# A change to a kernel

A Trainium2 kernel in Tile. Each change is traced through the code before it is run; then its result is given, and at the end why.

## The inputs

From the reference program:

~~~python
D_MODEL = 1024
BATCH = 1
SEQ = 2048
DEPTH = 1
DEC_BATCH = 8
DEC_SEQ = 1
PAST_LEN = 8192
PAGE_SIZE = 128
MIX_WIDTH = D_MODEL
DN_HEADS = 4
DN_DK = 128
DN_DV = 128
DN_QK = DN_HEADS * DN_DK
DN_V = DN_HEADS * DN_DV
CONV_CH = 2 * DN_QK + DN_V
CONV_W = 4
DN_CHUNK = 64
AT_HEADS = 8
AT_HEAD_DIM = 64
AT_WIDTH = AT_HEADS * AT_HEAD_DIM
BRANCHES = ((128, 1), (512, 4), (2048, 16))
WINDOW = 2048
D_FF = 4 * D_MODEL
IN_SIZES = (CONV_CH, DN_V, DN_HEADS, DN_HEADS, 3 * AT_WIDTH)
IN_DIM = CONV_CH + DN_V + 2 * DN_HEADS + 3 * AT_WIDTH
EPS = 1e-6
kernel_name = 'hymba_gdn_dilated_alibi_step'
_drawn_inputs = setup_inputs
def setup_inputs(seed: int = 0) -> dict:
    key = jax.random.key(seed)
    ks = jax.random.split(key, 18)
    f32 = jnp.float32
    nrm = jax.random.normal
    buf = min(WINDOW, PAST_LEN)
    dt = jnp.exp(jax.random.uniform(ks[10], (DEPTH, DN_HEADS), f32, minval=np.log(1e-3), maxval=np.log(1e-1)))
    return {
        'x_prompt': nrm(ks[0], (BATCH, SEQ, D_MODEL), f32),
        'x_sample': nrm(ks[1], (DEC_BATCH, DEC_SEQ, D_MODEL), f32),
        'state_conv': nrm(ks[2], (DEPTH, DEC_BATCH, CONV_W - 1, CONV_CH), f32),
        'state_ssm': 0.05 * nrm(ks[3], (DEPTH, DEC_BATCH, DN_HEADS, DN_DK, DN_DV), f32),
        'cache_win_k': nrm(ks[4], (DEPTH, DEC_BATCH, buf, AT_HEADS, AT_HEAD_DIM), f32),
        'cache_win_v': nrm(ks[5], (DEPTH, DEC_BATCH, buf, AT_HEADS, AT_HEAD_DIM), f32),
        'ln_mix': 1.0 + 0.02 * nrm(ks[6], (DEPTH, D_MODEL), f32),
        'w_in': nrm(ks[7], (DEPTH, D_MODEL, IN_DIM), f32) * D_MODEL ** -0.5,
        'dn_conv_w': nrm(ks[8], (DEPTH, CONV_W, CONV_CH), f32) * CONV_W ** -0.5,
        'dn_a_log': jnp.log(jax.random.uniform(ks[9], (DEPTH, DN_HEADS), f32, minval=1.0, maxval=16.0)),
        'dn_dt_bias': dt + jnp.log(-jnp.expm1(-dt)),
        'dn_norm': 1.0 + 0.02 * nrm(ks[11], (DEPTH, DN_DV), f32),
        'w_out': nrm(ks[12], (DEPTH, MIX_WIDTH, D_MODEL), f32) * MIX_WIDTH ** -0.5,
        'ln_ffn': 1.0 + 0.02 * nrm(ks[13], (DEPTH, D_MODEL), f32),
        'w_ffn_up': nrm(ks[14], (DEPTH, D_MODEL, D_FF), f32) * D_MODEL ** -0.5,
        'w_ffn_down': nrm(ks[15], (DEPTH, D_FF, D_MODEL), f32) * D_FF ** -0.5,
        'ln_final': 1.0 + 0.02 * nrm(ks[16], (D_MODEL,), f32),
    }
def setup_inputs(seed=0):
    import zlib
    import numpy as np
    out = dict(_drawn_inputs(seed))
    spreads = {}
    factors = {'dn_norm': 6.396, 'ln_ffn': 3.18, 'ln_final': 2.859}
    for name, (base, spread) in spreads.items():
        noise = np.random.default_rng([zlib.crc32(name.encode()), seed]).standard_normal(out[name].shape)
        drawn = base * np.exp(spread * noise) if base else spread * noise
        out[name] = __import__('jax').numpy.asarray(drawn.astype(out[name].dtype))
    for name, factor in factors.items():
        out[name] = (out[name] * factor).astype(out[name].dtype)
    return out
~~~

## The kernel

This version passes the check below. Parts that the changes do not touch are left out, as marked.

~~~python
import math
from contextlib import ExitStack, contextmanager
import concourse.bass as bass
import concourse.tile as tile
from concourse import mybir
F32 = mybir.dt.float32
F32R = mybir.dt.float32r
I32 = mybir.dt.int32
AF = mybir.ActivationFunctionType
OP = mybir.AluOpType
AX = mybir.AxisListType
PSUM = bass.MemoryType.PSUM
DRAM = bass.MemoryType.DRAM
T = 2048
NB = 8
TT = T + NB
NORM1 = (((0, 256), (256, 256), (512, 512)), ((1024, 512), (1536, 384), (1920, 136)))
IN_PIECES = (((0, 512), (512, 512)), ((1024, 512), (1536, 260), (1796, 260)))
GROUPS = (((0, 512),), ((512, 512),), ((1024, 512),), ((1536, 260), (1796, 260)))
# ... lines 20 to 22 left out
NCH = T // 128
# ... lines 24 to 29 stand in the diff
        self.stage(0)
        tc.cur_priority = 0
        pool = lambda n, b, **k: ctx.enter_context(tc.tile_pool(name=n, bufs=b, **k))
# ... lines 33 to 36 left out
        self.dr = pool("dr", 1, space=DRAM)
# ... lines 38 to 43 stand in the diff
        self.lanes = {k: 1000 + i * 1000000 + n * 300000 for n, k in enumerate(("feed", "mixer", "dense"))}
    @contextmanager
    def lane(self, k):
        tc = self.tc
        old, tc.cur_priority = tc.cur_priority, self.lanes[k]
# ... lines 49 to 54 stand in the diff
        return self.psf.tile([128, 512], F32, name="fbank", tag="fbank")
    def bank(self):
        return self.psb.tile([128, 512], F32, name="bank", tag="bank")
    def consts(self):
        nc, I, cst = self.nc, self.I, self.cst
        self.ident = cst.tile([128, 128], F32, name="ident")
        nc.gpsimd.iota(self.ident, pattern=[[1, 128]], base=0, channel_multiplier=-1,
                       allow_small_or_imprecise_dtypes=True)
        self.triu = cst.tile([128, 128], F32, name="triu")
        nc.vector.tensor_scalar(self.triu, self.ident, 0.0, None, op0=OP.is_ge)
        nc.vector.tensor_scalar(self.ident, self.ident, 0.0, None, op0=OP.is_equal)
# ... lines 66 to 97 left out
        self.d_st = dr.tile([2, 4, T, 4], F32, name="d_st")
# ... lines 99 to 151 left out
    def split(self, hi, lo, x, eng):
        self.nc.scalar.activation(hi, x, AF.Copy)
        return eng.tensor_tensor(out=lo, in0=x, in1=hi, op=OP.subtract)
# ... lines 155 to 168 left out
    def dense(self, w, wo, hi, lo, off, n, p=None):
        nc = self.nc
        K = len(hi)
        whi, wlo = w
        p = p or self.psd.tile([128, 512], F32, name="dense", tag="dense")
# ... lines 174 to 181 stand in the diff
        base = 1024 * half
        rb = P.tile([128, HALF], F32, name="rb", bufs=2)
        for i, (c0, n) in enumerate(NORM1[half]):
# ... lines 185 to 205 left out
        self.nc.scalar.activation(hi, x, AF.Copy, scale=ln)
        self.nc.vector.scalar_tensor_tensor(lo, x, ln, hi, op0=OP.mult, op1=OP.subtract)
    def in_proj(self, half, hi, lo, rb):
        nc, P, I = self.nc, self.P, self.I
        self.rb, self.rb0 = rb, 1024 * half
        base = 1024 * half
        first = {"c": 0, "z": 12, "aq": 16, "ak": 20, "av": 24}
        order = [("c", j) for j in (4, 5, 6, 7, 8, 9, 10, 11, 0, 1, 2, 3)] + [("ba", 0)]
# ... lines 214 to 244 left out
        for c0, n in IN_PIECES[half]:
# ... lines 246 to 266 left out
    def scaled(self, out, p, c0, n, scale=1.0):
# ... lines 268 to 312 left out
        hi, lo = [P.tile([128, 512], F32, name="xs", bufs=2) for _ in range(2)]
# ... lines 314 to 364 left out
        cs = slice(8 * half, 8 * half + 8)
# ... lines 366 to 388 left out
        return self.D.tile([128, 4, 128], F32, name="dw", tag="dw", bufs=6)
    def dn_first(self, c):
        nc, D = self.nc, self.D
# ... lines 392 to 399 left out
        v3 = lambda a: a.rearrange("p (h t) -> p h t", h=4)
        nak = D.tile([128, 4, 512], F32, name="nak", bufs=2)
        nc.vector.tensor_tensor(out=r, in0=r, in1=bc(self.gc), op=OP.subtract)
# ... lines 403 to 418 stand in the diff
        nc.scalar.activation(nak[:, 2, :], pk, AF.Copy)
        ss = self.ssqk[:, c, :]
        nc.vector.tensor_reduce(ss, sq, axis=AX.X, op=OP.add)
# ... lines 422 to 425 left out
        nk = D.tile([128, 4], F32, name="dnk")
        nc.vector.tensor_tensor(out=nk, in0=ss[:, 4:8], in1=rs[:, 4:8], op=OP.mult)
        cc_ = self.cc[:, c, :]
        nc.vector.tensor_tensor(out=cc_, in0=rs[:, 4:8], in1=rs[:, 4:8], op=OP.mult)
# ... lines 430 to 450 stand in the diff
            d = self.d_blk[hc].rearrange("(c h b) (j i) -> c b j h i", c=8, h=4, j=32)[cc, b]
            nc.sync.dma_start(d, v3(nak[:, 0, :])[32 * b:32 * b + 32, :, 32 * b:32 * b + 32])
    def dn_blocks(self, half):
        nc, D = self.nc, self.D
# ... lines 455 to 460 left out
        for i in range(31, 0, -1):
# ... lines 462 to 464 left out
            nc.vector.tensor_tensor(out=u[:, 0:i, i:32], in0=u[:, 0:i, i:32], in1=t[:, 0:i, 0:32 - i],
                                    op=OP.subtract)
# ... lines 467 to 477 stand in the diff
        nc.sync.dma_start(x[:, 0:8], self.d_dn[0:8, :, c * 128:(c + 1) * 128].rearrange("j p t -> p j t"))
# ... lines 479 to 485 left out
        blk = lambda a, b: a[hc].rearrange("(c h b) (j i) -> c b j h i", c=8, h=4, j=32)[cc, b]
        for b in range(4):
            q = slice(32 * b, 32 * b + 32)
            nc.sync.dma_start(u[q, :, q], blk(self.d_u, b))
        for b in range(2):
            q = slice(32 * b, 32 * b + 32)
# ... lines 492 to 497 stand in the diff
            nc.tensor.matmul(p[32:64, h, 0:32], N[0:32, h, 32:64], ti[0:32, h, 0:32], start=True, stop=True,
                             tile_position=(0, 32))
            nc.tensor.matmul(pb[96:128, h, 0:32], N[64:96, h, 96:128], t2[64:96, h, :], start=True, stop=True,
# ... lines 501 to 506 stand in the diff
                             tile_position=(32, 0))
            nc.tensor.matmul(pb[64:96, h, 0:32], zt[96:128, h, 0:32], u[96:128, h, 96:128], start=True, stop=True,
                             tile_position=(96, 64))
            nc.tensor.matmul(p[32:64, h, 0:32], u[32:64, h, 32:64], zt[32:64, h, 0:32], start=True, stop=True,
                             tile_position=(32, 32))
# ... lines 512 to 528 stand in the diff
            pk, pq = self.bank(), self.bank()
            for h in range(4):
                nc.tensor.matmul(pk[:, hs[h]], x[:, 4 + h, :], S[:, h, :], start=True, stop=True)
# ... lines 532 to 537 left out
            for h in range(4):
                nc.scalar.activation(qs[:, h, :], pq[:, hs[h]], AF.Copy, scale=self.egc[:, c, h:h + 1])
            sd = self.wt()
            nc.gpsimd.tensor_tensor(out=sd, in0=S, in1=self.egl[:, c, :].unsqueeze(2).to_broadcast([128, 4, 128]),
# ... lines 542 to 547 stand in the diff
        x2 = self.wt()
        x1 = self.wt()
        nc.vector.tensor_tensor(out=x2, in0=v3(px), in1=self.c2[:, c, :].unsqueeze(2).to_broadcast([128, 4, 128]),
# ... lines 551 to 556 stand in the diff
        Sn = D.tile([128, 4, 128], F32, name="dS", bufs=2)
        if S is not None:
# ... lines 559 to 561 left out
        self.S = Sn
        po = self.bank()
# ... lines 564 to 577 left out
        nc.vector.tensor_scalar(ms, ms, EPS, None, op0=OP.add)
        rr = D.tile([128, 4], F32, name="drr")
# ... lines 580 to 585 stand in the diff
        mx = self.wt()
        nc.vector.scalar_tensor_tensor(mx, v3(pt), self.dnw, z, op0=OP.mult, op1=OP.mult)
        nc.sync.dma_start(self.d_mix[0:4, :, c * 128:(c + 1) * 128].rearrange("k p t -> p k t"), mx)
# ... lines 589 to 608 stand in the diff
        d = self.nd[:, 0]
# ... lines 610 to 617 left out
        self.nd2 = A.tile([128, 128], F32, name="nd2", bufs=1)
# ... lines 619 to 626 left out
# ... lines 627 to 715 stand in the diff
        for hh in range(2):
            s64 = slice(64 * hh, 64 * hh + 64)
# ... lines 718 to 720 left out
            for s in (s64, o64):
                nc.sync.dma_start(q[s], self.d_q[j, s64, t0:t1])
            nc.sync.dma_start(k[s64].bitcast(F32), self.d_kh[j, s64, 0:t1])
# ... lines 724 to 773 stand in the diff
        for b in range(2):
            s = A.tile([128, 4, 4], F32, name=f"al{b}")
            nc.sync.dma_start(s, self.d_st[b, j, t:t + 512].rearrange("(n p) f -> p n f", p=128))
            L.append(s)
        e = A.tile([128, 4, 6], F32, name="ae")
        w = A.tile([128, 4, 6], F32, name="aw")
        nm = A.tile([128, 4, 2], F32, name="anm")
        nc.vector.tensor_tensor(out=nm, in0=L[0][:, :, 0:2], in1=L[1][:, :, 0:2], op=OP.min)
        nc.vector.tensor_tensor(out=nm, in0=nm, in1=L[2][:, :, 0:2], op=OP.min)
        for b in range(3):
            nc.vector.tensor_tensor(out=e[:, :, 2 * b:2 * b + 2], in0=nm, in1=L[b][:, :, 0:2], op=OP.subtract)
        nc.scalar.activation(e, e, AF.Exp)
        for b in range(3):
            c = slice(2 * b, 2 * b + 2)
            nc.vector.tensor_tensor(out=w[:, :, c], in0=e[:, :, c], in1=L[b][:, :, 2:4], op=OP.mult)
        nc.vector.tensor_tensor(out=nm, in0=w[:, :, 0:2], in1=w[:, :, 2:4], op=OP.add)
        nc.vector.tensor_tensor(out=nm, in0=nm, in1=w[:, :, 4:6], op=OP.add)
        nc.vector.reciprocal(nm, nm)
        for b in range(3):
            c = slice(2 * b, 2 * b + 2)
            nc.vector.tensor_tensor(out=e[:, :, c], in0=e[:, :, c], in1=nm, op=OP.mult)
# ... lines 795 to 805 stand in the diff
            nc.vector.tensor_tensor(out=o[b], in0=p, in1=o[b], op=OP.mult)
            if b:
                nc.gpsimd.tensor_tensor(out=o[0], in0=o[0], in1=o[b], op=OP.add)
        nc.sync.dma_start(self.d_mix[4 + j, :, t:t + 512], o[0])
    def sample_dn(self):
        nc, S, I, O = self.nc, self.SP, self.I, self.O
# ... lines 812 to 816 left out
        for i in range(4):
# ... lines 818 to 820 left out
            if i:
                nc.vector.tensor_tensor(out=y, in0=y, in1=t, op=OP.add)
# ... lines 823 to 828 stand in the diff
        nc.vector.tensor_scalar(ss, p[:, 0:64], EPS, None, op0=OP.add)
# ... lines 830 to 842 left out
# ... lines 843 to 848 stand in the diff
            for h in range(4):
                nc.tensor.matmul(p[:, 2 * h:2 * h + 2], s0[:, h, :], kq[:, :, h, b], start=True, stop=True)
            nc.vector.tensor_copy(v0[:, b], p[:, 0:8].rearrange("p (h a) -> p h a", a=2))
        vn, o, t1 = tl([128, 8, 4], "svn"), tl([128, 8, 4], "so"), tl([128, 8, 4], "st1")
        yv = y[:, 8:12, :].rearrange("p h b -> p b h")
        nc.vector.tensor_tensor(out=t1, in0=v0[:, :, :, 0], in1=g, op=OP.mult)
        nc.vector.tensor_tensor(out=t1, in0=yv, in1=t1, op=OP.subtract)
# ... lines 856 to 867 stand in the diff
        nc.vector.tensor_scalar(ms, p[:, 0:32], 1.0 / 128, EPS, op0=OP.mult, op1=OP.add)
        self.rsqrt(rr, ms, t2)
        nc.vector.tensor_tensor(out=o, in0=o, in1=rr.rearrange("p (b h) -> p b h", b=8), op=OP.mult)
# ... lines 871 to 876 stand in the diff
        nc.vector.tensor_copy(vr, p[0:32, 0:128])
        nc.sync.dma_start(self.d_s[1].rearrange("(r d) -> r d", r=32), vr)
        for b in range(8):
            s0 = S.tile([128, 4, 128], F32, name="ss0", bufs=4)
# ... lines 881 to 889 left out
    def sample_attn(self):
        nc, S, I, O = self.nc, self.SP, self.I, self.O
# ... lines 892 to 897 stand in the diff
            nc.scalar.activation(rows[:, w, :], p[0:8, :], AF.Copy)
# ... lines 899 to 913 left out
        for br in range(3):
# ... lines 915 to 917 left out
        def rowsof(cache, b, br):
# ... lines 919 to 924 stand in the diff
                kt = S.tile([128, 512], F32, name="skt", bufs=8)
                nc.sync.dma_start(kt, rowsof(I["ck"], b, br))
                (nc.gpsimd if br else nc.vector).tensor_tensor(out=kt, in0=kt, in1=qb, op=OP.mult)
                nc.vector.tensor_reduce(sc[:, br, 8 * b:8 * b + 8], kt.rearrange("p (h d) -> p h d", h=8),
                                        axis=AX.X, op=OP.add)
        for br in range(3):
# ... lines 931 to 936 stand in the diff
# ... lines 937 to 944 left out
# ... lines 945 to 950 stand in the diff
        pT = tl([128, 3, 64], "apT")
        nc.vector.tensor_copy(pT, p[:, 0:192].rearrange("p (a b) -> p a b", a=3))
# ... lines 953 to 955 left out
        nc.vector.tensor_tensor(out=pr.rearrange("p (h d) -> p h d", h=8),
# ... lines 957 to 966 stand in the diff
                nc.sync.dma_start(vt, rowsof(I["cv"], b, br))
                dst = vt if br else acc
# ... lines 969 to 980 left out
        nc.vector.tensor_tensor(out=om, in0=p[:, 0:32].rearrange("p (j b) -> p j b", j=4), in1=om, op=OP.add)
# ... lines 982 to 990 stand in the diff
        hi, lo = [], []
# ... lines 992 to 1002 left out
        nc, I = self.nc, self.I
# ... lines 1004 to 1022 left out
        hi, lo = [self.stile() for _ in range(8)], [self.stile() for _ in range(8)]
# ... lines 1024 to 1047 left out
        nc, I, P = self.nc, self.I, self.P
# ... lines 1049 to 1051 left out
        for c0, n in GROUPS[g]:
# ... lines 1053 to 1061 left out
    def down(self, g, c, us, y):
        nc, I = self.nc, self.I
        g0 = GROUPS[g][0][0]
        hi, lo = [u[0] for u in us], [u[1] for u in us]
        ws = {}
        order = [(m, p) for m in range(8) for p in GROUPS[g]]
        if c == 7 and g == 3:
            order = [(m, p) for p in GROUPS[g] for m in range(8)]
        for m, (c0, n) in order:
# ... lines 1071 to 1074 left out
            with self.lane("feed"):
                nc.vector.tensor_tensor(out=y[m][:, s], in0=p[:, :n], in1=y[m][:, s], op=OP.add)
# ... lines 1077 to 1082 stand in the diff
            uu = {}
            for f in range(4):
                uu[f] = self.up(g, f, h2)
            for c in range(8):
# ... lines 1087 to 1092 stand in the diff
                    h2 = self.norm2(g + 1, yn)
                self.down(g, c, [uu[4 * c + k] for k in range(4)], y)
            if g < 3:
                self.final(g, y, *GROUPS[g][0])
            y = yn
    def copy_piece(self, i, ins):
        nc, I, O = self.nc, self.I, self.O
# ... lines 1100 to 1110 left out
def program(nc, tc, I, O):
    with ExitStack() as ctx:
        b = Build(nc, tc, ctx, I, O)
        nc.gpsimd.dma_start(O["s_conv2"], I["stc2"])
        with ExitStack() as left:
            b.W, b.ahead = left.enter_context(b.pool("W1", 3)), 3
            b.P = left.enter_context(b.pool("P1", 2))
            with b.pool("HA", side="right") as HA:
# ... lines 1119 to 1124 left out
                b.in_proj(0, hA, lA, rA)
# ... lines 1126 to 1150 stand in the diff
    x = np.concatenate([d["x_prompt"][0], d["x_sample"][:, 0]], axis=0)
# ... lines 1152 to 1155 left out
    ins = {"xT": c(x.T.reshape(8, 128, TT).transpose(1, 0, 2))}
# ... lines 1157 to 1168 left out
    st = d["state_conv"][0]
# ... lines 1170 to 1194 left out
    I = {k: nc.dram_tensor(k, v.shape, mybir.dt.from_np(v.dtype), kind="ExternalInput").ap() for k, v in arrays.items()}
# ... lines 1196 to 1200 left out
~~~

## The check

Each version is built for the chip and then run in the instruction-level simulator with its race detector on. The run must end, and the outputs must be finite and agree with the reference within bounds. A version can fail by a data race, a semaphore race, a deadlock, NaN or inf, wrong values, a read of memory that it has not written, or a refusal by the build. The simulator fills memory that was never written with NaN and refuses most reads of bytes that still belong to an earlier tile. Tile gives a tile its slot at its first write; tiles of one tag take their slots in the order in which the code first writes them, while other ready work may be reordered; a deadlock over slots is found when the kernel is built.

## Change 1, to the kernel above

~~~diff
--- before.py
+++ after.py
@@ -24,6 +24,7 @@
 BIG = 1.0e30
 COPY_FROM, COPY_UNITS = 20, 260
 COPY_LANE, COPY_LAG = 'mixer', 1
+STEP = 9.5
 class Build:
     def __init__(self, nc, tc, ctx, I, O):
         self.nc, self.tc, self.I, self.O = nc, tc, I, O
@@ -38,6 +39,7 @@
         self.w0 = None
         self.pace = []
         self.units = -COPY_FROM
+        self.mixers, self.mark, self.credit, self.last = None, 0, 0, None
         self.consts()
         self.scratch()
     def stage(self, i):
@@ -49,6 +51,19 @@
         yield
         self.lanes[k] = tc.cur_priority
         tc.cur_priority = old
+    def mix_step(self):
+        with self.lane("mixer"), self.tc.issue_after(self.last):
+            if next(self.mixers, None) is None:
+                self.mixers = None
+    def advance(self, products):
+        self.credit += products
+        while self.credit >= STEP:
+            self.credit -= STEP
+            if self.mixers is not None:
+                self.mix_step()
+    def drain(self, mark):
+        while self.mark < mark:
+            self.mix_step()
     def pool(self, name, bufs=1, side="left"):
         return self.tc.tile_pool(name=name, bufs=bufs, side=side, reuse_waits="tile")
     def fbank(self):
@@ -174,8 +189,10 @@
         with self.lane("dense"):
             for i, (a, x) in enumerate(((whi, hi), (whi, lo), (wlo, hi))):
                 for k in range(K):
-                    nc.tensor.matmul(p[:, :n], a[:, wo + k * 128:wo + (k + 1) * 128], x[k][:, off:off + n],
-                                     start=i == 0 and k == 0, stop=i == 2 and k == K - 1)
+                    self.last = nc.tensor.matmul(p[:, :n], a[:, wo + k * 128:wo + (k + 1) * 128],
+                                                 x[k][:, off:off + n], start=i == 0 and k == 0,
+                                                 stop=i == 2 and k == K - 1).ins
+                self.advance(K * n / 512)
         return p
     def norm1(self, half, hi, lo, X, nx):
         nc, I, P = self.nc, self.I, self.P
@@ -403,16 +420,14 @@
         nc.gpsimd.affine_select(out=r, in_=r, pattern=[[0, 4], [1, 128]], compare_op=OP.is_ge, fill=-BIG,
                                 base=0, channel_multiplier=-1)
         nc.scalar.activation(r, r, AF.Exp)
-        pq, pk, pv = self.bank(), self.bank(), self.bank()
+        yield 1
+        pk, pq = self.bank(), self.bank()
         for h in range(4):
             s = slice(h * 128, (h + 1) * 128)
             nc.tensor.transpose(pk[:, s], x[:, 4 + h, :], self.ident)
         for h in range(4):
             s = slice(h * 128, (h + 1) * 128)
             nc.tensor.transpose(pq[:, s], x[:, h, :], self.ident)
-        for h in range(4):
-            s = slice(h * 128, (h + 1) * 128)
-            nc.tensor.transpose(pv[:, s], x[:, 8 + h, :], self.ident)
         sq = D.tile([128, 8, 128], F32, name="dsq")
         nc.scalar.activation(sq[:, 0:4], v3(pq), AF.Square)
         nc.scalar.activation(sq[:, 4:8], v3(pk), AF.Square)
@@ -430,21 +445,27 @@
         nc.vector.tensor_tensor(out=cc_, in0=cc_, in1=self.beta[:, c, :], op=OP.mult)
         c2 = self.c2[:, c, :]
         nc.vector.tensor_tensor(out=c2, in0=c2, in1=cc_, op=OP.mult)
+        yield 1
+        pv, pa = self.bank(), self.bank()
+        for h in range(4):
+            s = slice(h * 128, (h + 1) * 128)
+            nc.tensor.transpose(pv[:, s], x[:, 8 + h, :], self.ident)
         nc.vector.tensor_tensor(out=v3(nak[:, 3, :]), in0=v3(pv), in1=nk.unsqueeze(2).to_broadcast([128, 4, 128]),
                                 op=OP.mult)
-        pa, pb = self.bank(), self.bank()
         for h in range(4):
             s = slice(h * 128, (h + 1) * 128)
             nc.tensor.matmul(pa[:, s], x[:, 4 + h, :], x[:, 4 + h, :], start=True, stop=True)
-        for h in range(4):
-            s = slice(h * 128, (h + 1) * 128)
-            nc.tensor.matmul(pb[:, s], x[:, 4 + h, :], x[:, h, :], start=True, stop=True)
         for h in range(4):
             s = slice(h * 128, (h + 1) * 128)
             nc.vector.scalar_tensor_tensor(nak[:, 0, s], pa[:, s], cc_[:, h:h + 1], r[:, h, :],
                                            op0=OP.mult, op1=OP.mult)
         nc.gpsimd.affine_select(out=v3(nak[:, 0, :]), in_=v3(nak[:, 0, :]), pattern=[[0, 4], [1, 128]],
                                 compare_op=OP.is_gt, fill=0.0, base=0, channel_multiplier=-1)
+        yield 1
+        pb = self.bank()
+        for h in range(4):
+            s = slice(h * 128, (h + 1) * 128)
+            nc.tensor.matmul(pb[:, s], x[:, 4 + h, :], x[:, h, :], start=True, stop=True)
         nc.vector.tensor_tensor(out=v3(nak[:, 1, :]), in0=v3(pb), in1=r, op=OP.mult)
         nc.sync.dma_start(self.d_nak[c], nak)
         for b in range(4):
@@ -467,11 +488,10 @@
         nc.vector.tensor_copy(t, u.rearrange("p j i -> p i j"))
         nc.sync.dma_start(self.d_u[half], u.rearrange("p j i -> p (j i)"))
         nc.sync.dma_start(self.d_t[half], t.rearrange("p j i -> p (j i)"))
-    def dn_scan(self, c):
+    def dn_inverse(self, c, out):
         nc, D = self.nc, self.D
         hc, cc = divmod(c, 8)
         v3 = lambda a: a.rearrange("p (h t) -> p h t", h=4)
-        hs = [slice(h * 128, (h + 1) * 128) for h in range(4)]
         nak = D.tile([128, 4, 512], F32, name="nak", bufs=2)
         nc.sync.dma_start(nak, self.d_nak[c])
         x = D.tile([128, 12, 128], F32, name="dx", bufs=2)
@@ -492,6 +512,8 @@
             nc.sync.dma_start(ti[q, :, q], blk(self.d_t, b))
         nc.sync.dma_start(t2[64:96], blk(self.d_t, 2))
         N = v3(nak[:, 0, :])
+        out += [nak, x, u]
+        yield 1
         zt = D.tile([128, 4, 64], F32, name="dzt")
         p, pb = v3(self.bank()), v3(self.bank())
         for h in range(4):
@@ -501,6 +523,7 @@
                              tile_position=(64, 96))
         nc.vector.tensor_copy(zt[32:64, :, 0:32], p[32:64, :, 0:32])
         nc.scalar.activation(zt[96:128, :, 0:32], pb[96:128, :, 0:32], AF.Copy)
+        yield 1
         p, pb = v3(self.bank()), v3(self.bank())
         for h in range(4):
             nc.tensor.matmul(p[0:32, h, 0:32], zt[32:64, h, 0:32], u[32:64, h, 32:64], start=True, stop=True,
@@ -512,17 +535,24 @@
         nc.vector.tensor_scalar(u[0:32, :, 32:64], p[0:32, :, 0:32], -1.0, None, op0=OP.mult)
         nc.scalar.activation(u[64:96, :, 96:128], pb[64:96, :, 0:32], AF.Copy, scale=-1.0)
         nc.vector.tensor_scalar(ti[32:64, :, 0:32], p[32:64, :, 0:32], -1.0, None, op0=OP.mult)
+        yield 1
         p = v3(self.bank())
         for h in range(4):
             nc.tensor.matmul(p[64:128, h, 0:64], N[0:64, h, 64:128], ti[:, h, :], start=True, stop=True,
                              tile_position=(0, 64))
         zt = D.tile([128, 4, 64], F32, name="dzt")
         nc.vector.tensor_copy(zt[64:128], p[64:128, :, 0:64])
+        yield 1
         p = v3(self.bank())
         for h in range(4):
             nc.tensor.matmul(p[0:64, h, 0:64], zt[64:128, h, :], u[64:128, h, 64:128], start=True, stop=True,
                              tile_position=(64, 0))
         nc.vector.tensor_scalar(u[0:64, :, 64:128], p[0:64, :, 0:64], -1.0, None, op0=OP.mult)
+    def dn_scan(self, c, nak, x, u):
+        nc, D = self.nc, self.D
+        v3 = lambda a: a.rearrange("p (h t) -> p h t", h=4)
+        hs = [slice(h * 128, (h + 1) * 128) for h in range(4)]
+        z = x[:, 8:12]
         S = self.S
         rho = self.wt()
         if S is not None:
@@ -542,6 +572,7 @@
                                     op=OP.mult)
         else:
             nc.vector.tensor_copy(rho, v3(nak[:, 3, :]))
+        yield 1
         px = self.bank()
         for h in range(4):
             nc.tensor.matmul(px[:, hs[h]], u[:, h, :], rho[:, h, :], start=True, stop=True)
@@ -551,6 +582,7 @@
                                 op=OP.mult)
         for h in range(4):
             nc.scalar.activation(x1[:, h, :], px[:, hs[h]], AF.Copy, scale=self.cc[:, c, h:h + 1])
+        yield 1
         pS = self.bank()
         for h in range(4):
             nc.tensor.matmul(pS[:, hs[h]], nak[:, 2, hs[h]], x2[:, h, :], start=True, stop=True)
@@ -580,6 +612,8 @@
         self.rsqrt(rr, ms, t4)
         nc.vector.tensor_tensor(out=f, in0=f, in1=rr, op=OP.mult)
         nc.vector.tensor_tensor(out=osq, in0=o, in1=f.unsqueeze(2).to_broadcast([128, 4, 128]), op=OP.mult)
+        yield 1
+        yield 1
         pt = self.bank()
         for h in range(4):
             nc.tensor.transpose(pt[:, hs[h]], osq[:, h, :], self.ident)
@@ -589,20 +623,36 @@
         if c % 8 == 7:
             nc.sync.dma_start(self.d_S if c < NCH - 1 else self.O["p_ssm"].rearrange("p h t -> p (h t)"),
                               Sn.rearrange("p h t -> p (h t)"))
-    def delta(self, half):
-        cs = range(8 * half, 8 * half + 8)
+    def together(self, *gens):
+        gens = list(gens)
+        while gens:
+            gens = [g for g in gens if next(g, None) is not None]
+            if gens:
+                yield 1
+    def delta_first(self, half):
         with self.pool("DF", side="right") as self.D:
-            for c in cs:
-                self.dn_first(c)
+            for c in range(8 * half, 8 * half + 8):
+                yield from self.dn_first(c)
         with self.pool("DB", side="right") as self.D:
             self.dn_blocks(half)
+    def delta_scan(self, half):
         with self.pool("DS", side="right") as self.D:
             self.S = None
             if half:
                 self.S = self.D.tile([128, 4, 128], F32, name="dS", bufs=2)
                 self.nc.sync.dma_start(self.S.rearrange("p h t -> p (h t)"), self.d_S)
-            for c in cs:
-                self.dn_scan(c)
+            c0 = 8 * half
+            ready, coming = [], []
+            yield from self.dn_inverse(c0, ready)
+            for c in range(c0, c0 + 8):
+                gens = [self.dn_scan(c, *ready)]
+                if c < c0 + 7:
+                    gens.append(self.dn_inverse(c + 1, coming))
+                yield from self.together(*gens)
+                ready, coming = coming, []
+                if c == 3:
+                    self.mark = 1
+                yield 1
     def attn_consts(self):
         nc, A = self.nc, self.A
         self.nd = A.tile([128, 2, 256], F32, name="nd", bufs=1)
@@ -627,89 +677,82 @@
         nc.vector.tensor_scalar(u[0:12], t[0:12], 0.0, None, op0=OP.is_equal)
         nc.vector.tensor_scalar(t[0:12], t[0:12], 6.0, None, op0=OP.is_equal)
         nc.vector.tensor_tensor(out=self.sel.rearrange("p b d -> p (b d)"), in0=u[0:12], in1=t[0:12], op=OP.add)
-    def attn_block(self, j, nd, i, pS, nk, so, pv):
+    def attn_softmax(self, j, b):
         nc, A = self.nc, self.A
-        st = A.tile([128, 2, 256], F32, name="as", bufs=3)
+        nk, so, i = b["nk"], b["so"], b["i"]
+        b["p"] = st = A.tile([128, 2, 256], F32, name="as", bufs=3)
         for hh in range(2):
-            nc.vector.tensor_tensor_reduce(out=st[:, hh, :nk], in0=pS[hh], in1=nd, op0=OP.add, op1=OP.min,
+            nc.vector.tensor_tensor_reduce(out=st[:, hh, :nk], in0=b["s"][hh], in1=b["nd"], op0=OP.add, op1=OP.min,
                                            scale=-(2.0 ** -(2 * j + hh + 1)), scalar=3.0e38,
                                            accum_out=so[:, i, hh:hh + 1])
         for hh in range(2):
             nc.scalar.activation(st[:, hh, :nk], st[:, hh, :nk], AF.Exp, bias=so[:, i, hh:hh + 1],
                                  scale=-1.0, accum_out=so[:, i, 2 + hh:3 + hh])
-        nkb = -(-nk // 128)
-        m = min(nk, 128)
+    def attn_turn(self, b):
+        nc, A = self.nc, self.A
+        nkb = -(-b["nk"] // 128)
+        m = min(b["nk"], 128)
         pT = self.bank()
         for hh in range(2):
             for kb in range(nkb):
                 w = hh * nkb + kb
-                nc.tensor.transpose(pT[:m, w * 128:(w + 1) * 128], st[:, hh, kb * 128:kb * 128 + m], self.ident)
+                nc.tensor.transpose(pT[:m, w * 128:(w + 1) * 128], b["p"][:, hh, kb * 128:kb * 128 + m], self.ident)
         pt = A.tile([128, 4, 128], F32, name="apt")
         w = 2 * nkb
         dst, src = pt[:m, :w, :], pT[:m, :w * 128].rearrange("p (a b) -> p a b", b=128)
-        if i % 2:
+        if b["i"] % 2:
             nc.vector.tensor_copy(dst, src)
         else:
             nc.scalar.activation(dst, src, AF.Copy)
-        pv(i, nkb, pt[:m])
-    def attn_wide(self, j, hf, qd, qr, ks, v, so):
+        b["pt"], b["nkb"] = pt[:m], nkb
+    def attn_wide(self, hf, qd, i, qr, ks, so):
         nc = self.nc
-        po = self.bank()
         nk = 64 * (hf + 1)
-        def pv(i, nkb, pt):
+        p = self.bank()
+        for hh in range(2):
             for r in range(2):
-                for hh in range(2):
-                    s64 = slice(64 * hh, 64 * hh + 64)
-                    nc.tensor.matmul(po[s64, 128 * i + 64 * r:128 * i + 64 * r + 64], v[0:nk, 2 * i + r, s64],
-                                     pt[:, hh, 64 * r:64 * r + 64], start=True, stop=True,
-                                     tile_position=(0, 64 * hh))
-        pS = [self.bank(), self.bank()]
-        for hh in range(2):
-            for i in range(4):
-                for r in range(2):
-                    n = 2 * (4 * qd + i) + r
-                    nc.tensor.matmul(pS[hh][64 * r:64 * r + 64, 128 * i:128 * i + nk], qr[hh][:, n:1024:16],
-                                     ks[hh].bitcast(F32)[:, n:16 * nk:16], start=True, stop=True,
-                                     tile_position=(0, 64 * r))
-        for i in range(4):
-            self.attn_block(j, self.nd2[:, 128 - nk:], i, [p[:, 128 * i:128 * i + nk] for p in pS], nk, so, pv)
-        return po
-    def attn_near(self, j, br, hf, qd, qh, ql, ks, v, so):
-        nc = self.nc
-        po = self.bank()
-        dil = 4 ** br
-        if br == 0:
-            b0 = 8 * hf + 4 * qd
-            blk = [(128 * (b0 + i), b0 + i > 0, i + (b0 > 0)) for i in range(4)]
-        else:
-            a = 2 * hf + qd
-            blk = [(512 * a + i, a > 0, 4 * (a > 0) + i) for i in range(4)]
-        def pv(i, nkb, pt):
-            for kb in range(nkb):
-                vb = blk[i][2] - (nkb - 1 - kb) * (1 if br == 0 else 4)
-                for hh in range(2):
-                    s64 = slice(64 * hh, 64 * hh + 64)
-                    nc.tensor.matmul(po[s64, 128 * i:128 * i + 128], v[:, vb, s64], pt[:, hh * nkb + kb, :],
-                                     start=kb == 0, stop=kb == nkb - 1, tile_position=(0, 64 * hh))
-        for i0 in (0, 2):
-            pS = [self.bank(), self.bank()]
+                n = 2 * (4 * qd + i) + r
+                nc.tensor.matmul(p[64 * r:64 * r + 64, 256 * hh:256 * hh + nk], qr[hh][:, n:1024:16],
+                                 ks[hh].bitcast(F32)[:, n:16 * nk:16], start=True, stop=True,
+                                 tile_position=(0, 64 * r))
+        return dict(s=[p[:, 256 * hh:256 * hh + nk] for hh in range(2)], nk=nk, nd=self.nd2[:, 128 - nk:], so=so, i=i)
+    def attn_wide_out(self, b, po, v):
+        for r in range(2):
             for hh in range(2):
                 s64 = slice(64 * hh, 64 * hh + 64)
-                for i in (i0, i0 + 1):
-                    t0, prev, _ = blk[i]
-                    k0 = t0 - 128 * dil * prev
-                    tq = t0 - 1024 * hf - 512 * qd
-                    q = slice(tq, tq + 127 * dil + 1, dil)
-                    k = slice(k0, k0 + 255 * dil + 1, dil)
-                    out = pS[hh][:, 256 * (i - i0):256 * (i - i0) + 256]
-                    nc.tensor.matmul(out, qh[hh][:, q], ks[hh][:, k], start=True, stop=False)
-                    nc.tensor.matmul(out, ql[s64, q], ks[hh][s64, k], start=False, stop=True)
-            for i in (i0, i0 + 1):
-                nk = 256 if blk[i][1] else 128
-                s = slice(256 * (i - i0), 256 * (i - i0) + nk)
-                self.attn_block(j, self.nd[:, br, 256 - nk:], i, [p[:, s] for p in pS], nk, so, pv)
-        return po
-    def attn_pair(self, j, hf):
+                c = 128 * b["i"] + 64 * r
+                self.nc.tensor.matmul(po[s64, c:c + 64], v[0:b["nk"], 2 * b["i"] + r, s64],
+                                      b["pt"][:, hh, 64 * r:64 * r + 64], start=True, stop=True,
+                                      tile_position=(0, 64 * hh))
+    def attn_near(self, br, hf, qd, i, qh, ql, ks, so):
+        nc = self.nc
+        dil = 4 ** br
+        t0 = 1024 * hf + 512 * qd + (128 * i if br == 0 else i)
+        prev = t0 >= 128 * dil
+        k0 = t0 - 128 * dil * prev
+        tq = t0 % 512
+        q, k = slice(tq, tq + 127 * dil + 1, dil), slice(k0, k0 + 255 * dil + 1, dil)
+        p = self.bank()
+        for hh in range(2):
+            s64 = slice(64 * hh, 64 * hh + 64)
+            out = p[:, 256 * hh:256 * hh + 256]
+            nc.tensor.matmul(out, qh[hh][:, q], ks[hh][:, k], start=True, stop=False)
+            nc.tensor.matmul(out, ql[s64, q], ks[hh][s64, k], start=False, stop=True)
+        nk = 256 if prev else 128
+        return dict(s=[p[:, 256 * hh:256 * hh + nk] for hh in range(2)], nk=nk, nd=self.nd[:, br, 256 - nk:], so=so, i=i)
+    def attn_near_out(self, br, hf, qd, b, po, v):
+        i, nkb = b["i"], b["nkb"]
+        if br == 0:
+            own, step = i + (hf + qd > 0), 1
+        else:
+            own, step = 4 * (hf + qd > 0) + i, 4
+        for kb in range(nkb):
+            for hh in range(2):
+                s64 = slice(64 * hh, 64 * hh + 64)
+                self.nc.tensor.matmul(po[s64, 128 * i:128 * i + 128], v[:, own - (nkb - 1 - kb) * step, s64],
+                                      b["pt"][:, hh * nkb + kb, :], start=kb == 0, stop=kb == nkb - 1,
+                                      tile_position=(0, 64 * hh))
+    def attn_load(self, j, hf):
         nc, A = self.nc, self.A
         t0, t1 = 1024 * hf, 1024 * hf + 1024
         qr, ks = [], []
@@ -724,50 +767,108 @@
             nc.sync.dma_start(k[o64].bitcast(F32), self.d_kl[j, s64, 0:t1])
             qr.append(q)
             ks.append(k)
+        return qr, ks
+    def attn_split(self, qr, qd):
+        nc, A = self.nc, self.A
+        qh, ql = [], A.tile([128, 512], F32R, name="aql", bufs=1)
+        c = slice(512 * qd, 512 * qd + 512)
+        for hh in range(2):
+            s64 = slice(64 * hh, 64 * hh + 64)
+            h = A.tile([128, 512], F32R, name=f"aqh{hh}", bufs=1)
+            nc.scalar.activation(h, qr[hh][:, c], AF.Copy)
+            nc.gpsimd.tensor_tensor(out=ql[s64], in0=qr[hh][s64, c], in1=h[s64], op=OP.subtract)
+            qh.append(h)
+        return qh, ql
+    def attn_values(self, j, hf, br, qd):
+        nc = self.nc
         dv = self.d_v[:, j * 128:(j + 1) * 128]
-        nk = 64 * (hf + 1)
-        o2 = A.tile([128, 1024], F32, name="ao2", bufs=1)
-        s2 = A.tile([128, 8, 4], F32, name="as2", bufs=1)
-        for qd in range(2):
-            v = A.tile([128, 8, 128], F32, name="av")
+        v = self.A.tile([128, 8, 128], F32, name="av")
+        a0 = 1024 * hf + 512 * qd
+        if br == 2:
+            nk = 64 * (hf + 1)
             nc.sync.dma_start(v[0:nk], dv[0:16 * nk].rearrange("(p n) d -> p n d", n=16)[:, 8 * qd:8 * qd + 8])
-            po = self.attn_wide(j, hf, qd, qr, ks, v, s2[:, 4 * qd:4 * qd + 4])
-            nc.scalar.activation(o2.rearrange("c (p m) -> c m p", m=16)[:, 8 * qd:8 * qd + 8],
-                                 po.rearrange("c (m p) -> c m p", p=64), AF.Copy)
-        d = self.d_st[1, j, t0:t1].rearrange("(p m r) f -> r p m f", m=8, r=2)
-        for r in range(2):
-            nc.sync.dma_start(d[r], s2[64 * r:64 * r + 64])
-        for qd in range(2):
-            qh, ql = [], A.tile([128, 512], F32R, name="aql", bufs=1)
-            c = slice(512 * qd, 512 * qd + 512)
-            for hh in range(2):
-                s64 = slice(64 * hh, 64 * hh + 64)
-                h = A.tile([128, 512], F32R, name=f"aqh{hh}", bufs=1)
-                nc.scalar.activation(h, qr[hh][:, c], AF.Copy)
-                nc.gpsimd.tensor_tensor(out=ql[s64], in0=qr[hh][s64, c], in1=h[s64], op=OP.subtract)
-                qh.append(h)
-            v = A.tile([128, 8, 128], F32, name="av")
-            a0 = t0 + 512 * qd
+        elif br == 1:
             for i, a in enumerate(range(max(a0 - 512, 0), a0 + 512, 512)):
                 nc.sync.dma_start(v[:, 4 * i:4 * i + 4], dv[a:a + 512].rearrange("(p r) d -> p r d", r=4))
-            s1 = A.tile([128, 4, 4], F32, name="as1")
-            po = self.attn_near(j, 1, hf, qd, qh, ql, ks, v, s1)
-            o1 = A.tile([128, 512], F32, name="ao1")
-            nc.scalar.activation(o1.rearrange("c (p i) -> c i p", i=4), po.rearrange("c (i p) -> c i p", i=4), AF.Copy)
-            nc.sync.dma_start(self.d_st[0, j, a0:a0 + 512].rearrange("(p r) f -> p r f", r=4), s1)
-            v = A.tile([128, 8, 128], F32, name="av")
+        else:
             b0 = max(a0 - 128, 0)
             nc.sync.dma_start(v[:, 0:(a0 + 512 - b0) // 128], dv[b0:a0 + 512].rearrange("(n p) d -> p n d", p=128))
-            s0 = A.tile([128, 4, 4], F32, name="as0")
-            po = self.attn_near(j, 0, hf, qd, qh, ql, ks, v, s0)
-            o0 = A.tile([128, 512], F32, name="ao0")
-            nc.scalar.activation(o0, po, AF.Copy)
-            self.attn_combine(j, a0, s0, (o0, o1, o2[:, c]))
+        return v
+    def attn_blocks(self, hf):
+        nc, A = self.nc, self.A
+        order = [(j, br, qd) for j in range(4) for br, qd in ((2, 0), (2, 1), (1, 0), (0, 0), (1, 1), (0, 1))]
+        coming = None
+        for n, (j, br, qd) in enumerate(order):
+            if n % 6 == 0:
+                qr, ks = self.attn_load(j, hf)
+                o = {}
+            v = coming or self.attn_values(j, hf, br, qd)
+            if br == 1:
+                qh, ql = self.attn_split(qr, qd)
+            t = 1024 * hf + 512 * qd
+            if br == 2:
+                if qd == 0:
+                    o2 = A.tile([128, 1024], F32, name="ao2", bufs=1)
+                    s2 = A.tile([128, 8, 4], F32, name="as2", bufs=1)
+                so = s2[:, 4 * qd:4 * qd + 4]
+            else:
+                so = A.tile([128, 4, 4], F32, name=f"as{br}", bufs=2)
+            po = None
+            for i in range(4):
+                if br == 2:
+                    b = self.attn_wide(hf, qd, i, qr, ks, so)
+                else:
+                    b = self.attn_near(br, hf, qd, i, qh, ql, ks, so)
+                self.attn_softmax(j, b)
+                if i == 3:
+                    if br == 1:
+                        nc.sync.dma_start(self.d_st[0, j, t:t + 512].rearrange("(p r) f -> p r f", r=4), so)
+                    elif br == 2 and qd == 1:
+                        d = self.d_st[1, j, 1024 * hf:1024 * hf + 1024].rearrange("(p m r) f -> r p m f", m=8, r=2)
+                        for r in range(2):
+                            nc.sync.dma_start(d[r], s2[64 * r:64 * r + 64])
+                    coming = self.attn_values(order[n + 1][0], hf, *order[n + 1][1:]) if n + 1 < len(order) else None
+                def out(b, j=j, br=br, qd=qd, t=t, i=i, v=v, o2=o2, so=so, o=o):
+                    if i == 0:
+                        o["po"] = self.bank()
+                    po = o["po"]
+                    if br == 2:
+                        self.attn_wide_out(b, po, v)
+                    else:
+                        self.attn_near_out(br, hf, qd, b, po, v)
+                    if i < 3:
+                        return None
+                    if br == 2:
+                        nc.scalar.activation(o2.rearrange("c (p m) -> c m p", m=16)[:, 8 * qd:8 * qd + 8],
+                                             po.rearrange("c (m p) -> c m p", p=64), AF.Copy)
+                    elif br == 1:
+                        o[1] = A.tile([128, 512], F32, name="ao1")
+                        nc.scalar.activation(o[1].rearrange("c (p i) -> c i p", i=4),
+                                             po.rearrange("c (i p) -> c i p", i=4), AF.Copy)
+                    else:
+                        o0 = A.tile([128, 512], F32, name="ao0")
+                        nc.scalar.activation(o0, po, AF.Copy)
+                        return self.attn_combine(j, t, so, (o0, o[1], o2[:, 512 * qd:512 * qd + 512]))
+                b["out"] = out
+                yield b
     def attention(self, half):
         with self.pool(f"A{half}", 2, side="right") as self.A:
             self.attn_consts()
-            for j in range(4):
-                self.attn_pair(j, half)
+            first = second = None
+            ends = []
+            blocks = self.attn_blocks(half)
+            while True:
+                if second:
+                    e = second["out"](second)
+                    if e:
+                        ends.append(e)
+                ends = [e for e in ends if next(e, None) is not None]
+                if first:
+                    self.attn_turn(first)
+                second, first = first, next(blocks, None)
+                if not (first or second or ends):
+                    break
+                yield 1
     def attn_combine(self, j, t, s0, o):
         nc, A = self.nc, self.A
         L = [s0]
@@ -795,11 +896,14 @@
         x = A.tile([128, 4, 12], F32R, name="ax")
         nc.vector.tensor_copy(x[:, :, 0:6], e)
         nc.vector.tensor_tensor(out=x[:, :, 6:12], in0=e, in1=x[:, :, 0:6], op=OP.subtract)
+        yield 1
+        yield 1
         p = self.bank()
         for n in range(4):
             nc.tensor.transpose(p[0:12, 128 * n:128 * n + 128], x[:, n, :].bitcast(F32), self.ident)
         xr = A.tile([12, 512], F32R, name="axr", bufs=1)
         nc.scalar.activation(xr, p[0:12, :], AF.Copy)
+        yield 1
         for b in range(3):
             p = self.bank()
             nc.tensor.matmul(p, self.sel[:, b, :], xr, start=True, stop=True)
@@ -823,6 +927,7 @@
         nc.scalar.activation(t, y, AF.Tanh)
         nc.vector.scalar_tensor_tensor(y, t, 1.0, y, op0=OP.add, op1=OP.mult)
         nc.vector.tensor_tensor(out=t, in0=y, in1=y, op=OP.mult)
+        yield 1
         p = self.bank()
         nc.tensor.matmul(p[:, 0:64], self.ones, t[:, 0:8, :].rearrange("p j b -> p (j b)"), start=True, stop=True)
         ss, rs, tt = tl([128, 64], "sss"), tl([128, 64], "srs"), tl([128, 64], "stt")
@@ -843,6 +948,7 @@
         hb = lambda a: a.rearrange("p b h -> p h b")
         v0 = tl([128, 8, 4, 2], "sv0")
         for b in range(8):
+            yield 1
             s0 = S.tile([128, 4, 128], F32, name="ss0", bufs=4)
             nc.sync.dma_start(s0, I["sssm"][:, 4 * b:4 * b + 4, :])
             p = self.bank()
@@ -856,12 +962,14 @@
         nc.vector.tensor_tensor(out=vn, in0=t1, in1=beta, op=OP.mult)
         qk = tl([128, 4, 8], "sqk")
         nc.vector.tensor_tensor(out=qk, in0=kq[:, 0], in1=kq[:, 1], op=OP.mult)
+        yield 1
         p = self.bank()
         nc.tensor.matmul(p[:, 0:32], self.ones, qk.rearrange("p h b -> p (h b)"), start=True, stop=True)
         nc.vector.tensor_tensor(out=t1, in0=p[:, 0:32].rearrange("p (h b) -> p b h", h=4), in1=vn, op=OP.mult)
         nc.vector.tensor_tensor(out=o, in0=v0[:, :, :, 1], in1=g, op=OP.mult)
         nc.vector.tensor_tensor(out=o, in0=o, in1=t1, op=OP.add)
         nc.vector.tensor_tensor(out=t1, in0=o, in1=o, op=OP.mult)
+        yield 1
         p = self.bank()
         nc.tensor.matmul(p[:, 0:32], self.ones, t1.rearrange("p b h -> p (b h)"), start=True, stop=True)
         ms, rr, t2 = tl([128, 32], "sms"), tl([128, 32], "srr"), tl([128, 32], "st2")
@@ -871,6 +979,7 @@
         mx = tl([128, 4, 8], "smx")
         nc.vector.scalar_tensor_tensor(mx, hb(o), self.dnw, self.sz, op0=OP.mult, op1=OP.mult)
         nc.sync.dma_start(self.d_mix[0:4, :, T:TT].rearrange("k p t -> p k t"), mx)
+        yield 1
         p = self.bank()
         nc.tensor.transpose(p[0:32, 0:128], vn.rearrange("p b h -> p (b h)"), self.ident)
         vr = tl([32, 128], "svr")
@@ -892,6 +1001,7 @@
         tl = lambda sh, nm, **k: S.tile(sh, F32, name=nm, **k)
         rows = tl([8, 3, 512], "arow")
         for w in range(3):
+            yield 1
             p = self.bank()
             for j in range(4):
                 nc.tensor.transpose(p[0:8, j * 128:(j + 1) * 128], self.sat[:, 4 * w + j, :], self.ident)
@@ -919,6 +1029,7 @@
             dil = 4 ** br
             return cache[b, T - 128 * dil:T:dil, :]
         for b in range(8):
+            yield 1
             qb = S.tile([128, 512], F32, name="sqb", bufs=2)
             nc.sync.dma_start(qb, self.d_s[2:3, 512 * b:512 * b + 512].to_broadcast([128, 512]))
             for br in range(3):
@@ -931,6 +1042,7 @@
             s3 = sc[:, br, :].rearrange("p (b h) -> p b h", b=8)
             nc.vector.scalar_tensor_tensor(s3, s3, pc[:, br:br + 1], slope.unsqueeze(1).to_broadcast([128, 8, 8]),
                                            op0=OP.add, op1=OP.mult)
+        yield 1
         p = self.bank()
         for br in range(3):
             nc.tensor.transpose(p[0:64, br * 128:(br + 1) * 128], sc[:, br, :], self.ident)
@@ -945,6 +1057,7 @@
         nc.vector.tensor_reduce(l, s, axis=AX.X, op=OP.add)
         nc.vector.reciprocal(l, l)
         nc.vector.tensor_scalar(s, s, l, None, op0=OP.mult)
+        yield 1
         p = self.bank()
         for br in range(3):
             nc.tensor.transpose(p[:, br * 64:(br + 1) * 64], s[:, br * 128:(br + 1) * 128], self.ident[0:64, 0:64])
@@ -957,10 +1070,12 @@
                                 in0=rows[:, 2, :].rearrange("p (h d) -> p h d", h=8),
                                 in1=pn.unsqueeze(2).to_broadcast([8, 8, 64]), op=OP.mult)
         om = tl([128, 4, 8], "aom")
+        yield 1
         p2 = self.bank()
         for j in range(4):
             nc.tensor.transpose(p2[:, j * 8:(j + 1) * 8], pr[:, j * 128:(j + 1) * 128], self.ident[0:8, 0:8])
         for b in range(8):
+            yield 1
             acc = S.tile([128, 512], F32, name="savc")
             for br in range(3):
                 vt = S.tile([128, 512], F32, name="skt", bufs=8)
@@ -982,9 +1097,20 @@
         nc.sync.dma_start(self.d_mix[4:8, :, T:TT].rearrange("k p t -> p k t"), om)
     def samples(self):
         with self.pool("SP0", side="right") as self.SP:
-            self.sample_dn()
+            yield from self.sample_dn()
         with self.pool("SP1", side="right") as self.SP:
-            self.sample_attn()
+            yield from self.sample_attn()
+    def all_mixers(self, open_y):
+        yield from self.delta_first(0)
+        yield from self.attention(0)
+        yield from self.delta_scan(0)
+        yield from self.delta_first(1)
+        yield from self.attention(1)
+        open_y()
+        self.mark = 2
+        yield from self.delta_scan(1)
+        yield from self.samples()
+        self.mark = 3
     def load_mix(self, g):
         nc, P = self.nc, self.P
         g0, n = GROUPS[g][0][0], sum(n for _, n in GROUPS[g])
@@ -1077,6 +1203,7 @@
             if c == 7 and m == 7 and g == 3:
                 self.final(g, y, c0, n)
     def ffn(self, Ys, late):
+        self.drain(1)
         y = self.out_proj(0, Ys[0])
         h2 = self.norm2(0, y)
         for g in range(4):
@@ -1087,6 +1214,7 @@
                 for f in range(4 * c + 4, min(32, 4 * c + 8)):
                     uu[f] = self.up(g, f, h2)
                 if c == 7 and g < 3:
+                    self.drain(min(g + 2, 3))
                     if g == 1:
                         late()
                     yn = self.out_proj(g + 1, Ys[(g + 1) % 2])
@@ -1126,25 +1254,19 @@
                 with b.lane("mixer"):
                     rB = b.norm1(1, hB, lB, b.P, 2)
             b.stage(1)
-            with b.lane("mixer"):
-                b.delta(0)
-                b.attention(0)
+            Ys = []
+            b.mixers = b.all_mixers(lambda: Ys.append(ctx.enter_context(b.pool("Y4", 8, side="right"))))
             b.in_proj(1, hB, lB, rB)
             with b.lane("feed"):
                 nc.sync.dma_start(O["p_conv"], b.carry)
         b.stage(2)
-        with b.lane("mixer"):
-            b.attention(1)
-            Y4 = ctx.enter_context(b.pool("Y4", 8, side="right"))
-            b.delta(1)
-            b.samples()
         b.W, b.ahead = ctx.enter_context(b.pool("W2", 3)), 3
         b.P = ctx.enter_context(b.pool("P3", 6))
         b.H = ctx.enter_context(b.pool("H3", 32))
-        Y1 = ctx.enter_context(b.pool("Y3", 8))
+        Ys.insert(0, ctx.enter_context(b.pool("Y3", 8)))
         def late():
             b.W, b.ahead = ctx.enter_context(b.pool("W3", 3, side="right")), 5
-        b.ffn((Y1, Y4), late)
+        b.ffn(Ys, late)
 def host_inputs(d):
     import numpy as np
     c = np.ascontiguousarray
~~~

### Trace

1. The diff, hunk by hunk.
- `STEP`, `mixers`, `mark`, `credit`, `last`; `mix_step`, `advance`, `drain` step one generator under `issue_after(self.last)`.
- `dense`: records the last matmul, calls `advance(K * n / 512)` after each of three passes.
- `dn_first`: yields; banks taken as pk,pq / pv,pa / pb.
- `dn_scan` split into `dn_inverse` (hands on `nak, x, u`) and `dn_scan`; `together` interleaves scan c with inverse c+1; `mark = 1` at c == 3.
- Attention: one score bank per block, both heads in it; `attn_near_out` and `attn_wide_out` write `po`; three-stage pipeline; `coming` prefetches `av`.
- `attn_combine`, `sample_dn`, `sample_attn`: yields only.
- `all_mixers`, `ffn` drains, `program`: mixers traced inside `dense`; Y4 opened by `open_y`.

2. Generator bookkeeping. Every yield gives 1, so `next(..., None) is None` means the end. `drain(1)` stops at c == 3 of half 0, `drain(2)` after `open_y()`, so `Ys[1]` exists before `out_proj(1, Ys[1])`. `drain(3)` ends on the step that sets `mark = 3` and `mixers = None` together. Lists are rebound by `ready, coming = coming, []`, and `out +=` fills them in place. `self.last` is set by `in_proj(0)` before any step. This closes.

3. Who writes `d_mix` before `load_mix(g)`? Group 0 (tokens 0 to 511) needs `attention(0)` and chunks 0 to 3, both traced before `mark = 1`. Group 1 needs chunks 4 to 7, before mark 2. Groups 2 and 3 need mark 3, drained at g = 1. `d_S` is written at c = 7, read in `delta_scan(1)` later. Ordered.

4. Does a half-1 mixer run ahead of `in_proj(1)`? That projection has about 28 column blocks over 1032 columns: 28 × 3 × 8 × 1032 / 512 ≈ 1354 credits, / 9.5 ≈ 143 steps. Before `delta_first(1)` stand 24 yields in `delta_first(0)`, about 100 in `attention(0)` (96 blocks plus tail) and about 44 in `delta_scan(0)` (4 + 8 × 5): about 168. So half 1 starts after `in_proj(1)` is traced. Part of the order list is left out, so the count is approximate.

5. Pools. At step 143 a right-side pool (DS) is still open when the left stack closes and W2, P3, H3, Y3 open on the left. Each side keeps its own order as printed. HA closes before `b.stage(1)` if the dedent shown there holds. A space total cannot be formed.

6. Index rewrite in `attn_near`. br = 0: t0 = 128(8hf + 4qd + i), prev when t0 ≥ 128, as `b0 + i > 0`. br = 1: t0 = 512a + i, prev when a > 0. `tq = t0 % 512` equals the old value. `own` matches `blk[i][2]`, since b0 > 0 and a > 0 both equal hf + qd > 0. For hf = qd = 0, br = 0, i = 1: own 1, kb 0 reads `v[:, 0]`, loaded by `v[:, 0:4]`. Correct.

7. Score bank, written-bits. In `attn_near` head 0 runs start then accumulate on columns 0:256, then head 1 starts on 256:512. The second start clears bits only; head 0 is complete, and matmuls complete in program order. `attn_wide` and `attn_wide_out` use single start/stop matmuls. In `attn_near_out` the two heads interleave over kb but write partitions 0:64 and 64:128, different quadrants, which the Trainium skill, PSUM — Partial Sum Buffer, calls independent. Block i finishes before block i+1 starts. No lost sum.

8. Score bank, row tiles. Are two row tiles now in one bank? `attn_near` issues four matmuls into `p`:
- hh = 0: `qh[0][:, q]` over rows 0:128, then `ql[s64, q]` over rows 0:64;
- hh = 1: `qh[1][:, q]` over rows 0:128, then `ql[s64, q]` over rows 64:128.
All write 128 partitions of the same bank. Before the change `pS = [self.bank(), self.bank()]` gave the rows 0:64 matmul and the rows 64:128 matmul separate banks. The same skill page states that different row tiles of one tiling mode writing one bank × quadrant collide and that software must synchronise them. Two TensorE instructions get queue order only under Tile. Between them stands only a full-array matmul, which needs all rows, so the hardware has some reason to serialise; but no printed line places a wait between them, and its operands `qh[1]`, `ks[1]` are often already waited for. The suspicion does not close.

9. Slots of tag `bank`. Per attention step the code takes: `po` (at i = 0), combine banks, `pT`, the score bank. `po` lives four steps. Each score bank is read by `tensor_tensor_reduce` in the same step, `pT` by the copy in the same step. With `po` held, the rest need at most two further slots; the old code held `po`, two `pS` and `pT`, so at least four exist. In `together`, every bank is written and read within its step as printed. No cycle.

10. Single-buffer tiles across the pipeline. `o2` (bufs=1) of pair j+1 is first written at `out` of block 3 of the next pair. Let the last block of pair j be made at step s. Its `out` runs at s+2 and the combine advances at s+2, s+3, s+4, s+5, the last reading `o2`. The next pair's block 3 is made at s+4, its `out` at s+6. The read precedes the write. `s2` of pair j was last read by the `d[r]` DMA, long before. The default `o2=o2` binds the right tile; `o[1]` is read at call time, after br = 1's `out` and before the next one.

11. `av` has two slots. Unit n+1's values are written at step of block (n, 3). Unit n−1's last reader, `out` of block (n−1, 3), ran two steps earlier in trace. The slot is free in order. `as0` (bufs=2) is read at s+2, the next but one `as0` write comes far later. `as` (bufs=3) lives one step, `apt` one step. `coming or ...` tests a tile for truth; that behaviour is not printed.

12. DS pool: `nak` and `dx` (bufs=2) hold chunk c and c+1; chunk c+2 loads after scan c is traced. The allocation of `u`, `ti`, `t2` is left out, so the slot count of `u` across scan c and inverse c+1 is not settled. `z = x[:, 8:12]` relies on a load in those lines too.

13. Weighing. Index, mark and slot checks close. What stays open first in time is step 8: the first br = 1 block of `attention(0)` puts row tiles 0:64 and 64:128 into one bank with no printed wait. Space, the step margin and `u` are unseen and rank lower. The forecast is a PSUM bank conflict reported by the race detector.

Verdict before the run: it fails with a data race (chance of passing: 40 in 100).

### Result

The version failed with a data race.

~~~text
PsumBankConflict: PSUM bank conflict (core 0): PE WRITE(bank_4607) and the earlier PE WRITE(bank_4607) both use PSUM bank 5, partitions 0-31, and nothing orders them: the earlier instruction is PE instruction #2753 and engine PE is only synchronized with PE instructions through #2741. PSUM collision: two Tensor Engine matmuls from different row tiles (stationary operands at SBUF partitions 0 and 64, tiling mode 64x128) write the same PSUM bank quadrant (partitions 0-127 and 0-127) without ordering. The PE array runs different row tiles of one tiling mode concurrently; on trn2 this is NRT error 1004 (PSUM_COLLISION) at 4 or more fp32 columns per matmul and silently wrong sums at 1-2 columns.
Prior Instruction I-4609 :  PE Matmult wait:S[Pool_49]>=68 out=[dt.float32@bank_4607_set:[[512, 128], [1, 256]]] in=[dt.float32r@ak0_4246_set:[[1024, 64], [4, 256]], dt.float32r@aql_4599_set:[[512, 64], [4, 128]]] start_tensor_calc=False stop_tensor_calc=True tile_size=(64, 128) tile_position=(0, 0)  update:S[PE_49]++1
Current Instruction I-4611 :  PE Matmult wait:S[Pool_49]>=70 out=[dt.float32@bank_4607_set+256:[[512, 128], [1, 256]]] in=[dt.float32r@ak1_4252_set+65536:[[1024, 64], [4, 256]], dt.float32r@aql_4599_set+32768:[[512, 64], [4, 128]]] start_tensor_calc=False stop_tensor_calc=True tile_size=(64, 128) tile_position=(64, 0)  update:S[PE_49]++1
~~~

## Trying a fix

Step 8 found it: PE #2753 is the earlier `ql` matmul at (0, 0), I-4611 the later at (64, 0), both in `bank_4607`, bank 5, with PE synchronized only through #2741. Each head needs its own bank; wide scores and both output routines keep one row tile.

~~~diff
--- before.py
+++ after.py
@@ -733,12 +733,12 @@
         tq = t0 % 512
         q, k = slice(tq, tq + 127 * dil + 1, dil), slice(k0, k0 + 255 * dil + 1, dil)
-        p = self.bank()
+        p = [self.bank(), self.bank()]
         for hh in range(2):
             s64 = slice(64 * hh, 64 * hh + 64)
-            out = p[:, 256 * hh:256 * hh + 256]
+            out = p[hh][:, 0:256]
             nc.tensor.matmul(out, qh[hh][:, q], ks[hh][:, k], start=True, stop=False)
             nc.tensor.matmul(out, ql[s64, q], ks[hh][s64, k], start=False, stop=True)
         nk = 256 if prev else 128
-        return dict(s=[p[:, 256 * hh:256 * hh + nk] for hh in range(2)], nk=nk, nd=self.nd[:, br, 256 - nk:], so=so, i=i)
+        return dict(s=[x[:, :nk] for x in p], nk=nk, nd=self.nd[:, br, 256 - nk:], so=so, i=i)
     def attn_near_out(self, br, hf, qd, b, po, v):
         i, nkb = b["i"], b["nkb"]
~~~

Each bank now sees only one head's row tile, and its reuse waits for the Vector read. The new demand is one more `bank` slot per near block: `po` plus two scores, then `pT` while they drain. The old code held those four together, so a slot deadlock is unlikely. The wide path and the pipeline stay as they were. A later fault that the early stop hid remains the main risk. Chance of passing: 84 in 100.

The patched version passed the check.

The passing run confirms that one bank per head ends the collision and that the slots of `bank` suffice; the patched version was not run on a chip. It cures the fault: no bank now takes row tiles of both heads without a Vector read between them. It gives up the change's one score bank per near block, using half of each of two. `attn_wide` keeps its shared bank, and the printed lines show no other place to mend. The three edits were run only together.

## Why change 1 failed

The rule comes from the message and agrees with the Trainium skill, PSUM — Partial Sum Buffer: different row tiles of one tiling mode must not write one bank quadrant unsynchronised. Disjoint columns do not help. Before the change, `pS = [self.bank(), self.bank()]` gave each head its own bank, so both blocks in one bank used the same row tile.

On the chip (not run), the skill gives error 1004 for colliding row tiles at 4 or more fp32 columns per matmul. Whether the full-array `qh[1]` matmul, traced between the two, keeps them apart there is unsettled.

The trace in hindsight. Step 8 decided it, naming both `ql[s64, q]` matmuls and the lost `pS` pair. Step 2's "Every yield gives 1" is false, since `attn_blocks` ends each turn with `yield b`, a dict; a dict is not None either, so the step's conclusion stands. Step 8's "some reason to serialise" was a guess: the checker gave the matmul between no credit. Steps 4, 5, 9, 11 and 12 rested partly on left-out lines; step 4's counts (24 + 100 + 44 = 168, about 1354 / 9.5 ≈ 143) recount correctly. The failing version built, which settles space, slot cycles and `coming or` for it. The patched version leaves the step margin and `u` as they were and passed, so both hold in the simulator. No second fault showed.

To carry over. When a change merges two PSUM banks into one, list the start partition and row count of every matmul's operands writing that bank. Matmuls from different row tiles of one tiling mode, such as two 64-row matmuls from partitions 0 and 64, that write the same quadrant need separate banks, or a wait or an explicit drain between them, even on disjoint columns.
